# A change to a kernel

A Trainium2 kernel in raw Bass. Each change is traced through the code before it is run; then its result is given, and at the end why.

## The inputs

From the reference program:

~~~python
D_MODEL = 2048
BATCH = 1
SEQ = 256
DEPTH = 2
CHUNK = 64
EPS = 1e-6
NEG_INF = -1e30
RET_HEADS = 8
RET_DK = D_MODEL // 16
RET_DV = D_MODEL // 16
RET_QK = RET_HEADS * RET_DK
RET_WIDTH = RET_HEADS * RET_DV
ROPE_BASE = 10000.0
POOL_WIDTH = D_MODEL - RET_WIDTH
POOL_WINDOWS = (2, 4, 8, 16)
POOL_GROUPS = len(POOL_WINDOWS)
POOL_GROUP_DIM = POOL_WIDTH // POOL_GROUPS
ATTN_HEADS = 32
KV_HEADS = 4
HEAD_DIM = D_MODEL // ATTN_HEADS
WINDOW = 128
WINDOW_CHUNKS = WINDOW // CHUNK
D_FF = 4 * D_MODEL
EVEN_IN = 2 * RET_QK + 2 * RET_WIDTH + POOL_WIDTH
ODD_IN = (ATTN_HEADS + 2 * KV_HEADS) * HEAD_DIM
N_EVEN = (DEPTH + 1) // 2
N_ODD = DEPTH // 2
kernel_name = "hybrid_retention_pool_swa_trunk"
_drawn_inputs = setup_inputs
def setup_inputs(seed: int = 0) -> dict:
    key = jax.random.key(seed)
    ks = jax.random.split(key, 16)
    f32 = jnp.float32
    nrm = lambda k, shape, scale: (jax.random.normal(k, shape, f32) * scale)
    return {
        "x": nrm(ks[0], (BATCH, SEQ, D_MODEL), 1.0),
        "mix_norm": 1.0 + nrm(ks[1], (DEPTH, D_MODEL), 0.05),
        "mlp_norm": 1.0 + nrm(ks[2], (DEPTH, D_MODEL), 0.05),
        "w1": nrm(ks[3], (DEPTH, D_MODEL, D_FF), D_MODEL ** -0.5),
        "w2": nrm(ks[4], (DEPTH, D_FF, D_MODEL), D_FF ** -0.5),
        "rp_w_in": nrm(ks[5], (N_EVEN, D_MODEL, EVEN_IN), D_MODEL ** -0.5),
        "pool_w": nrm(ks[6], (N_EVEN, POOL_GROUPS, POOL_GROUP_DIM, POOL_GROUP_DIM), POOL_GROUP_DIM ** -0.5),
        "pool_scale": 1.0 + nrm(ks[7], (N_EVEN, POOL_WIDTH), 0.1),
        "rp_w_out": nrm(ks[8], (N_EVEN, D_MODEL, D_MODEL), D_MODEL ** -0.5),
        "attn_w_qkv": nrm(ks[9], (N_ODD, D_MODEL, ODD_IN), D_MODEL ** -0.5),
        "attn_b_qkv": nrm(ks[10], (N_ODD, ODD_IN), 0.02),
        "attn_sinks": nrm(ks[11], (N_ODD, ATTN_HEADS), 0.5),
        "attn_w_o": nrm(ks[12], (N_ODD, D_MODEL, D_MODEL), D_MODEL ** -0.5),
        "attn_b_o": nrm(ks[13], (N_ODD, D_MODEL), 0.02),
        "final_norm": 1.0 + nrm(ks[14], (D_MODEL,), 0.05),
    }
def setup_inputs(seed=0):
    import zlib
    import numpy as np
    out = dict(_drawn_inputs(seed))
    spreads = {}
    factors = {'attn_b_qkv': 5.333, 'attn_sinks': 8.0, 'attn_b_o': 4.639}
    for name, (base, spread) in spreads.items():
        noise = np.random.default_rng([zlib.crc32(name.encode()), seed]).standard_normal(out[name].shape)
        drawn = base * np.exp(spread * noise) if base else spread * noise
        out[name] = __import__('jax').numpy.asarray(drawn.astype(out[name].dtype))
    for name, factor in factors.items():
        out[name] = (out[name] * factor).astype(out[name].dtype)
    return out
~~~

## The kernel

This version passes the check below. Parts that the changes do not touch are left out, as marked.

~~~python
from contextlib import ExitStack
import numpy as np
import concourse.bass as bass
from concourse import mybir
F32 = mybir.dt.float32
F32R = mybir.dt.float32r
ACT = mybir.ActivationFunctionType
ALU = mybir.AluOpType
AX_X = mybir.AxisListType.X
P = 128
D = 2048
S = 256
EPS = 1e-6
NEG_INF = -1e30
TT = S // P
KT = D // P
COLS = 512
# ... lines 18 to 20 left out
G4 = D // COLS
CHUNK = 64
HEADS, DK = 8, 128
# ... lines 24 to 26 left out
KV, HD = 4, 64
# ... lines 28 to 31 left out
N_QKV = N_MLP0 + 2 * D_FF // COLS
N_WO = N_QKV + 5
N_MLP1 = N_WO + G4
N_END = N_MLP1 + 2 * D_FF // COLS
# ... lines 36 to 48 left out
def build_program(nc, x, gains, w1, w2, w_in, pool_w, pool_gain, w_out, w_qkv, b_qkv, sink_cols, w_o, b_o,
                  final_gain, ident_c, rotary_c, decay_c, window_c, out):
    with ExitStack() as ctx:
        def sb(name, shape, dt=F32):
            return ctx.enter_context(nc.sbuf_tensor(name, shape, dt))
        def sem(name):
            return ctx.enter_context(nc.semaphore(name))
        raw = sb("raw", [P, SLABS, SK, COLS])
        w_hi = sb("w_hi", [P, RING, SK, COLS], F32R)
        w_lo = sb("w_lo", [P, RING, SK, COLS], F32R)
        xs = sb("xs", [P, TT, D])
        a_hi = sb("a_hi", [P, KT, S], F32R)
        a_lo = sb("a_lo", [P, KT, S], F32R)
        b_hi = sb("b_hi", [P, KT, S], F32R)
        b_lo = sb("b_lo", [P, KT, S], F32R)
        z = sb("z", [P, TT, COLS])
        zr = sb("zr", [P, TT, COLS])
        junk = sb("junk", [P, COLS])
        ident = sb("ident", [P, P])
        gain = sb("gain", [P, 4, KT])
        pool_g = sb("pool_g", [P, 8])
        sinks = sb("sinks", [P, 4 * KV])
        sumsq = sb("sumsq", [P, 5, TT * G4])
        meansq = sb("meansq", [P, 5, TT])
# ... lines 73 to 79 stand in the diff
            n = int(np.prod(shape))
            v = scratch[:, off[0]:off[0] + n]
            off[0] += n
            if len(shape) == 2:
                v = v.rearrange("p (a b) -> p a b", a=shape[0])
            if len(shape) == 3:
                v = v.rearrange("p (a b c) -> p a b c", a=shape[0], b=shape[1])
            return v
        r_qT = part(4, S)
        r_kT = part(4, S)
        r_o = part(TT, 1024)
        decay = part(HEADS, S)
        window = part(4, 2 * P + TAIL)
        pool_m = part(4, 2, PG)
        trig = part(TT, 2, DK // 2)
        r_p = part(2, S + P)
        diffT = part(4, S)
        rot = part(TT, 4, DK // 2)
        off[0] = 0
        bias = part(2560)
        bo = part(D)
# ... lines 101 to 112 stand in the diff
        const_in = sem("const_in")
        mixer_in = sem("mixer_in")
        final_in = sem("final_in")
        hi_done = sem("hi_done")
        lo_done = sem("lo_done")
        slab_done = sem("slab_done")
        evac_done = sem("evac_done")
        post_done = sem("post_done")
        t_full = sem("t_full")
        t_free = sem("t_free")
        op_hi = sem("op_hi")
        aux_full = sem("aux_full")
        aux_free = sem("aux_free")
        sumsq_done = sem("sumsq_done")
        mean_done = sem("mean_done")
        rms_done = sem("rms_done")
        rstd_done = sem("rstd_done")
        p_done = sem("p_done")
        p_used = sem("p_used")
        o_out = sem("o_out")
        o_centred = sem("o_centred")
# ... lines 134 to 142 stand in the diff
        out_sent = sem("out_sent")
        block = ctx.enter_context(nc.Block())
        def acc_of(n, t):
            return acc[:, bass.ds((n % 2) * (2 * COLS) + t * COLS, COLS)] if not isinstance(n, int) \
                else acc[:, (n % 2) * 2 * COLS + t * COLS:(n % 2) * 2 * COLS + (t + 1) * COLS]
        def cols(t, start, size):
            return t[:, :, start:start + size] if isinstance(start, int) else t[:, :, bass.ds(start, size)]
        def rows(t, start, size):
            return t[:, start:start + size, :] if isinstance(start, int) else t[:, bass.ds(start, size), :]
        @block.sync
        def _(sp):
            def load(n, w, row, col, turn=0):
                for s in range(SLABS):
                    if isinstance(n, int) and n == 0 and s % 2 == 0:
                        c = slice(s // 2 * COLS, (s // 2 + 1) * COLS)
# ... lines 158 to 162 left out
                    cc = slice(col, col + COLS) if isinstance(col, int) else bass.ds(col, COLS)
# ... lines 164 to 167 left out
            for g in range(G4):
                load(g + N_OUT, w_out, 0, g * COLS, turn=SLABS // 2)
            def mlp(layer, n0):
                with sp.Fori(0, 4) as q:
                    with sp.Fori(0, G4) as g:
                        load(q * 8 + g + n0, w1[layer], 0, q * D + g * COLS)
                    with sp.Fori(0, G4) as g:
                        load(q * 8 + g + (n0 + 4), w2[layer], q * D, g * COLS)
            mlp(0, N_MLP0)
            load(N_QKV, w_qkv, 0, D)
            for g in range(G4):
                load(g + (N_QKV + 1), w_qkv, 0, g * COLS)
            for g in range(G4):
                load(g + N_WO, w_o, 0, g * COLS)
# ... lines 182 to 189 left out
        def _(pool):
            for dst, src in ((trig, rotary_c), (decay, decay_c),
                             (window, window_c), (pool_g[:], pool_gain), (sinks[:], sink_cols)):
# ... lines 193 to 195 left out
            pool.dma_start(bias, b_qkv.partition_broadcast(P)).then_inc(mixer_in, 16)
# ... lines 197 to 200 left out
            for t in range(TT):
                last = pool.tensor_tensor(xs[:, t, :], xs[:, t, :], bo, ALU.add)
            last.then_inc(bo_added, 1)
            pool.wait_ge(post_done, posts(N_WO - 1))
            pool.dma_start(fin_gain, final_gain.partition_broadcast(P)).then_inc(final_in, 16)
        @block.tensor
        def _(pe):
# ... lines 208 to 252 left out
            def scores(h2, U, kq_ready):
                pe.wait_ge(t_free, kq_ready)
                if U:
                    pe.wait_ge(aux_free, U)
                for i in range(2):
                    h = 2 * h2 + i
                    pe.matmul(aux[i][:, 0:S], r_kT[:, h, 0:P], r_qT[:, h, :], start=True, stop=True)
                    pe.matmul(aux[i][:, S:S + P], r_kT[:, h, P:S], r_qT[:, h, P:S],
                              start=True, stop=True).then_inc(aux_full, 1)
            def values(h2, Hd):
# ... lines 263 to 274 left out
            def retention(n, T, U, Hd):
                def first():
                    scores(0, U, T)
                def second():
# ... lines 279 to 284 left out
            def pooling(n, T, U):
                def differences():
                    pe.wait_ge(evac_done, n)
                    if U:
                        pe.wait_ge(aux_free, U)
                    for c in range(4):
                        g = 2 * (n - 7) + c // 2
                        d = aux[c // 2][:, (c % 2) * S:(c % 2 + 1) * S]
# ... lines 293 to 297 left out
                        if c % 2:
                            mm.then_inc(aux_full, 1)
                def mapped():
                    pe.wait_ge(aux_free, U + 2)
# ... lines 302 to 310 left out
            for n in range(1, N_IN):
# ... lines 312 to 317 left out
                elif n in (7, 8):
                    after = pooling(n, T, U)
                    T, U = T + 2, U + 2
# ... lines 321 to 352 left out
            def attention(n, g, T, U):
                def scores(two):
                    pe.wait_ge(aux_free, U + 2 * two)
                    for side in range(2):
                        rows_ = slice(side * HD, (side + 1) * HD)
                        for a in range(2):
                            for c in range(2):
                                chunk = 2 * two + c
                                win = (0, 0, 1, 2)[chunk]
                                o = (2 * a + c) * P
                                mm = pe.matmul(aux[side][:, o:o + P], a_qT[rows_, 4 * a + chunk, :],
                                               a_kT[rows_, g, win, :], start=True, stop=True)
                        mm.then_inc(aux_full, 1)
# ... lines 366 to 373 stand in the diff
                def values(two):
                    T1 = T + 4 + 3 * two
                    pe.wait_ge(t_free, T1)
                    for c in range(2):
                        chunk = 2 * two + c
                        win = (0, 0, 1, 2)[chunk]
                        o = tb[0].rearrange("p (k t) -> p k t", k=4)[:, :, c * CHUNK:(c + 1) * CHUNK]
                        for side in range(2):
                            v = v_pad[:, win * KV + g, (1 - side) * HD:(1 - side) * HD + P]
                            pr = probT[:, 4 * side:4 * side + 4, :].rearrange("p (a c) r -> p a c r", c=2)[:, :, c, :]
                            mm = pe.matmul(o, v, pr, start=(side == 0), stop=(side == 1))
                    mm.then_inc(t_full, 1)
                def run(*steps):
                    return lambda: [f(i) for f, i in steps]
                def queries():
                    transposes(T, z_tile, post_done, posts(n - 1))
                def scores0():
# ... lines 391 to 403 stand in the diff
                steps, later = attention(n, g, T, U)
                after = {s: (lambda fs: lambda: [f() for f in fs])(late.get(s, []) + steps.get(s, [])) for s in range(SLABS)}
                late = later
                if n < N_WO:
                    group(n, a_hi, a_lo, after)
                else:
                    group(n, b_hi, b_lo, after, need(T + 8))
                T, U = T + 8, U + 4
            wide(N_WO, b_hi, b_lo, T, 2)
# ... lines 413 to 415 left out
        def _(act):
# ... lines 417 to 425 left out
            def evac(n, func=ACT.Copy, norm=None):
                def run():
                    act.wait_ge(slab_done, SLABS * n)
                    if norm is not None:
                        act.wait_ge(rstd_done, norm + 1)
                    if not isinstance(n, int) or n >= 2:
                        act.wait_ge(post_done, posts(n - 2))
                    for t in range(TT):
                        s = 1.0 if norm is None else rstd[:, norm, t:t + 1]
                        last = act.activation(z[:, t, :], acc_of(n - 1, t), func, scale=s)
                    last.then_inc(evac_done, 1)
                return run
            def split(T, H, hi, kt, scales=None, halves=2):
                def run():
                    for b in range(halves):
                        act.wait_ge(t_full, T + b + 1)
                        if scales is None:
                            last = act.copy(rows(hi, kt + 2 * b, 2), tb[b].rearrange("p (k t) -> p k t", k=2))
                        else:
                            for k in range(2):
                                last = act.activation(rows(hi, kt + 2 * b + k, 1), tb[b][:, k * S:(k + 1) * S]
                                                      .rearrange("p (k t) -> p k t", k=1), ACT.Identity,
                                                      scale=scales(2 * b + k))
                        last.then_inc(op_hi, 1)
                return run
            def squares(norm, g, src, ready, value):
                def run():
                    for t in range(TT):
                        act.drain()
                        if t == 0:
                            act.wait_ge(ready, value)
                        s = t * G4 + g
                        s = sumsq[:, norm, s:s + 1] if isinstance(s, int) else sumsq[:, norm, bass.ds(s, 1)]
                        last = act.activation(junk[:], src(t), ACT.Square, accum_out=s)
                    act.drain().then_inc(sumsq_done, 1)
                return run
            def root(norm):
                def run():
                    act.wait_ge(mean_done, norm + 1)
                    act.activation(rms[:, norm, :], meansq[:, norm, :], ACT.Sqrt).then_inc(rms_done, 1)
# ... lines 466 to 477 left out
                def run():
                    for b in range(2):
                        act.wait_ge(t_full, T + b + 1)
                        act.copy(dst[:, 2 * b:2 * b + 2, :], tb[b].rearrange("p (k t) -> p k t", k=2)) \
                           .then_inc(t_free, 1)
                return run
            def results(T, half):
                def run():
                    act.wait_ge(t_full, T + 2)
                    for t in range(TT):
                        act.copy(r_o[:, t, half * COLS:(half + 1) * COLS], tb[t][:]).then_inc(t_free, 1)
                    act.drain().then_inc(o_out, 1)
                return run
            def deviations(half):
                def run():
                    act.wait_ge(o_centred, half + 1)
                    for t in range(TT):
                        last = act.activation(diffT[:, 2 * t:2 * t + 2, :].rearrange("p a b -> p (a b)"),
                                              r_o[:, t, half * COLS:(half + 1) * COLS], ACT.Square)
                    last.then_inc(o_square, 1)
                return run
            def o_root(half):
                def run():
                    act.wait_ge(o_var, half + 1)
                    act.activation(stat[:, 2, :], stat[:, 1, :], ACT.Sqrt).then_inc(o_std, 1)
                return run
            def differences(U):
                def run():
                    for b in range(2):
                        act.wait_ge(aux_full, U + b + 1)
                        act.copy(diffT[:, 2 * b:2 * b + 2, :], aux[b].rearrange("p (k t) -> p k t", k=2)) \
                           .then_inc(aux_free, 1)
                return run
            U = 0
            for n in range(N_IN):
                after = {}
                if n == 0:
                    after = {2 * j - 1: [split(2 * j, 2 * j, a_hi, 4 * j, gain_of(0, j))] for j in range(1, G4)}
                    for g, slot in enumerate((4, 6, 6, 7)):
                        after[slot] = after.get(slot, []) + [
                            squares(0, g, lambda t, g=g: xs[:, t, g * COLS:(g + 1) * COLS], x_in[g], 16)]
                elif n in (1, 2, 4, 5):
                    after = {2: [evac(n, ACT.Identity, 0)], 5: [copies(T, r_qT if n in (1, 4) else r_kT)]}
# ... lines 521 to 526 left out
                elif n in (3, 6):
                    after = {2: [evac(n, ACT.Identity, 0)], 7: [results(T, n // 6)]}
                    T, U = T + 2, U + 4
                elif n in (7, 8):
                    after = {2: [evac(n, ACT.Identity, 0)], 4: [differences(U)],
# ... lines 532 to 535 left out
                    T, H, U = T + 2, H + 2, U + 2
                elif n == 9:
                    after = {2: [evac(n, ACT.Silu, 0)], 4: [split(T, H, b_hi, 8)]}
                    T, H = T + 2, H + 2
                group(n, after)
            group(N_OUT, {2: [evac(N_OUT, ACT.Silu, 0)], 4: [split(T, H, b_hi, 12)]})
            T, H = T + 2, H + 2
            def x_post(n, norm, layer, g, T, H):
                return {2: [evac(n)],
# ... lines 545 to 553 left out
            def f_post(n, norm, g, T, H):
                return {2: [evac(n, ACT.Relu, norm)], 4: [split(T, H, b_hi, g * 4)]}
            def mlp(n0, norm, layer, next_norm, T, H):
                group(n0, last_x_post(n0, norm, layer, T, H))
                T, H = T + 2, H + 2
                with act.Fori(0, 3) as q:
# ... lines 560 to 564 left out
                    with act.Fori(0, 3) as i:
                        n = q * 8 + i + (n0 + 5)
                        group(n, {2: [evac(n)]})
                    n = q * 8 + (n0 + 8)
                    group(n, {2: [evac(n)]})
# ... lines 570 to 582 left out
            def keys(T):
                def run():
                    for b in range(2):
                        act.wait_ge(t_full, T + b + 1)
                        src = tb[b].rearrange("p (g t) -> p g t", g=2)
                        dst = a_kT[:, 2 * b:2 * b + 2, :, :]
                        act.copy(dst[:, :, 0, :], src[:, :, 0:P])
                        act.copy(dst[:, :, 2, :], src[:, :, P:S])
                        act.copy(dst[:, :, 1, 0:CHUNK], src[:, :, 2 * CHUNK:3 * CHUNK])
                        act.copy(dst[:, :, 1, CHUNK:P], src[:, :, CHUNK:2 * CHUNK])
                        act.drain().then_inc(t_free, 1)
# ... lines 594 to 611 stand in the diff
                        act.copy(probT[:, 4 * side:4 * side + 4, :], tb[side].rearrange("p (k t) -> p k t", k=4)) \
                           .then_inc(t_free, 1)
                def result(two):
# ... lines 615 to 633 stand in the diff
            with act.Fori(0, 3) as i:
                n = i + (n1 + 1)
                group(n, {2: [evac(n)], 3: [squares(4, i, lambda t: z[:, t, :], post_done, posts(n - 1))]})
            evac(N_END)()
            squares(4, 3, lambda t: z[:, t, :], post_done, posts(N_END - 1))()
            root(4)()
            act.wait_ge(rstd_done, 5)
            for h in range(2):
                c = slice(h * (D // 2), (h + 1) * (D // 2))
                act.activation(xs[:, 1, c], xs[:, 1, c], ACT.Copy, scale=rstd[:, 4, 1:2]).then_inc(out_ready1, 1)
        @block.vector
        def _(dve):
            def group(n, after):
                for s in range(SLABS):
                    dve.wait_ge(hi_done, SLABS * n + (s + 1))
                    dve.tensor_tensor(w_lo[:, s % RING, :, :], raw[:, s, :, :],
                                      w_hi[:, s % RING, :, :].bitcast(F32), ALU.subtract).then_inc(lo_done, 1)
# ... lines 651 to 653 left out
            def split(H, hi, lo, kt, scales=None):
                def run():
                    for b in range(2):
                        dve.wait_ge(op_hi, H + b + 1)
                        if scales is None:
                            last = dve.tensor_tensor(rows(lo, kt + 2 * b, 2), tb[b].rearrange("p (k t) -> p k t", k=2),
                                                     rows(hi, kt + 2 * b, 2).bitcast(F32), ALU.subtract)
                        else:
                            for k in range(2):
                                last = dve.scalar_tensor_tensor(
                                    out=rows(lo, kt + 2 * b + k, 1),
                                    in0=tb[b][:, k * S:(k + 1) * S].rearrange("p (k t) -> p k t", k=1),
                                    scalar=scales(2 * b + k), in1=rows(hi, kt + 2 * b + k, 1).bitcast(F32),
                                    op0=ALU.mult, op1=ALU.subtract)
                        last.then_inc(t_free, 1)
# ... lines 669 to 674 left out
            def mean(norm):
                def run():
                    dve.wait_ge(sumsq_done, G4 * (norm + 1))
                    dve.tensor_reduce(meansq[:, norm, :], sumsq[:, norm, :].rearrange("p (t g) -> p t g", g=G4),
                                      AX_X, ALU.add)
                    dve.drain()
                    dve.tensor_scalar(meansq[:, norm, :], meansq[:, norm, :], 1.0 / D, EPS, ALU.mult, ALU.add) \
                       .then_inc(mean_done, 1)
                return run
            def inverse(norm):
                def run():
                    dve.wait_ge(rms_done, norm + 1)
                    dve.reciprocal(rstd[:, norm, :], rms[:, norm, :]).then_inc(rstd_done, 1)
# ... lines 688 to 691 left out
            def rotate(n):
                def run():
                    dve.wait_ge(evac_done, n)
                    half = DK // 2
                    src = [z[:].rearrange("p t (h d) -> p t h d", h=4)[:, :, :, i * half:(i + 1) * half] for i in (0, 1)]
                    dst = [zr[:].rearrange("p t (h d) -> p t h d", h=4)[:, :, :, i * half:(i + 1) * half] for i in (0, 1)]
                    cos, sin = (trig[:, :, i, :].unsqueeze(2).broadcast_to([P, TT, 4, half]) for i in (0, 1))
                    dve.tensor_tensor(dst[0], src[0], cos, ALU.mult)
                    dve.tensor_tensor(rot, src[1], sin, ALU.mult)
                    dve.tensor_tensor(dst[1], src[0], sin, ALU.mult)
                    dve.drain()
                    dve.tensor_tensor(dst[0], dst[0], rot, ALU.subtract)
                    dve.drain()
                    dve.tensor_tensor(rot, src[1], cos, ALU.mult)
                    dve.drain()
                    dve.tensor_tensor(dst[1], dst[1], rot, ALU.add)
                    dve.drain().then_inc(post_done, 1)
                return run
            def decays(half, h2, U):
                def run():
                    for i in range(2):
                        h = 4 * half + 2 * h2 + i
                        dve.wait_ge(aux_full, U + i + 1)
                        if h2 == 1:
                            dve.wait_ge(p_used, 3 * half + i + 1)
                        dve.tensor_tensor(r_p[:, i, 0:S], aux[i][:, 0:S], decay[:, h, :], ALU.mult)
                        dve.tensor_tensor(r_p[:, i, S:S + P], aux[i][:, S:S + P], decay[:, h, 0:P], ALU.mult) \
                           .then_inc(aux_free, 1)
                        dve.drain().then_inc(p_done, 1)
# ... lines 721 to 726 left out
            def centre(half):
                def run():
                    o = heads_of(half)
                    dve.wait_ge(o_out, half + 1)
                    dve.tensor_reduce(per_head(0), o, AX_X, ALU.add)
                    dve.drain()
                    dve.tensor_scalar(stat[:, 0, :], stat[:, 0, :], 1.0 / DK, None, ALU.mult)
                    dve.drain()
                    dve.tensor_tensor(o, o, per_head(0).unsqueeze(3).broadcast_to([P, TT, 4, DK]), ALU.subtract) \
                       .then_inc(o_centred, 1)
                return run
            def variance(half):
                def run():
                    dve.wait_ge(o_square, half + 1)
                    sq = diffT.rearrange("p (t a) (h d) -> p t a h d", t=TT, h=2)
                    dve.tensor_reduce(stat[:, 1, :], diffT.rearrange("p a (h d) -> p (a h) d", h=2), AX_X, ALU.add)
                    dve.drain()
                    dve.tensor_scalar(stat[:, 1, :], stat[:, 1, :], 1.0 / DK, EPS, ALU.mult, ALU.add) \
                       .then_inc(o_var, 1)
                return run
            def scale(half):
                def run():
                    o = heads_of(half)
                    dve.wait_ge(o_std, half + 1)
                    dve.reciprocal(stat[:, 3, :], stat[:, 2, :])
                    dve.drain()
                    dve.tensor_tensor(o, o, per_head(3).unsqueeze(3).broadcast_to([P, TT, 4, DK]), ALU.mult)
                return run
            def gate(n, half):
                def run():
                    dve.wait_ge(evac_done, n)
                    dve.drain()
                    dve.tensor_tensor(z[:], z[:], r_o[:, :, half * COLS:(half + 1) * COLS], ALU.mult) \
                       .then_inc(post_done, 1)
                return run
            U = 0
# ... lines 763 to 791 left out
            def x_add(n, g, keep):
                def run():
                    dve.wait_ge(evac_done, n)
                    xg = cols(xs, g * COLS, COLS)
                    add = dve.tensor_tensor(xg, xg, z[:], ALU.add)
                    if not keep:
                        add.then_inc(post_done, 1)
                        return
                    dve.drain()
                    dve.tensor_copy(z[:], xg).then_inc(post_done, 1)
# ... lines 802 to 812 left out
            def f_post(n, g, H):
                def square():
                    dve.wait_ge(evac_done, n)
                    dve.tensor_tensor(z[:], z[:], z[:], ALU.mult).then_inc(post_done, 1)
# ... lines 817 to 833 left out
                    n = i + (n1 + 1)
                    group(n, f_post(n, i, i * 2 + H))
                group(n1 + 4, f_post(n1 + 4, 3, H + 6))
                return n1 + 4, H + 8
            x_posts(N_OUT, 1, H)
            H += 6
            n1, H = mlp(N_MLP0, 1, 1, H)
            x_posts(n1, 2, H)
# ... lines 842 to 847 stand in the diff
            H += 2
            def keys_values():
                dve.wait_ge(evac_done, N_QKV + 1)
                dve.wait_ge(mixer_in, 32)
                kd = zr[:].rearrange("p t (g u d) -> p t g u d", g=KV, u=2)
                for t in range(TT):
                    k = z[:, t, 0:KV * HD].rearrange("p (g d) -> p g d", g=KV)
                    for u in range(2):
                        dve.tensor_tensor(kd[:, t, :, u, :], k, bias[:, D:D + 256].rearrange("p (g d) -> p g d", g=KV),
                                          ALU.add)
                vb = bias[:, D + 256:D + 512].rearrange("p (g d) -> p g d", g=KV)
                for win, t, lo, hi in ((0, 0, 0, P), (2, 1, 0, P), (1, 1, 0, CHUNK), (1, 0, CHUNK, P)):
                    v = z[lo:hi, t, 256:512].rearrange("p (g d) -> p g d", g=KV)
# ... lines 861 to 918 stand in the diff
            n1, H = mlp(N_MLP1, 3, 3, H)
            dve.wait_ge(final_in, 16)
            def x_final(n, g):
                def run():
                    dve.wait_ge(evac_done, n)
                    xg = cols(xs, g * COLS, COLS)
                    dve.tensor_tensor(z[:], z[:], xg, ALU.add).then_inc(post_done, 1)
                    dve.wait_ge(post_done, posts(n - 1))
                    fg = fin_gain[:, bass.ds(g * COLS, COLS)] if not isinstance(g, int) else fin_gain[:, g * COLS:]
                    dve.tensor_tensor(xg, z[:], fg.unsqueeze(1).broadcast_to([P, TT, COLS]), ALU.mult)
# ... lines 929 to 934 left out
            dve.drain()
            for h in range(2):
                c = slice(h * (D // 2), (h + 1) * (D // 2))
                dve.tensor_scalar(xs[:, 0, c], xs[:, 0, c], rstd[:, 4, 0:1], None, ALU.mult).then_inc(out_ready0, 1)
def rotary_table():
    half = DK // 2
    inv_freq = (np.float32(10000.0) ** (-np.arange(half, dtype=np.float32) / np.float32(half))).astype(np.float32)
    ang = np.arange(S, dtype=np.float32)[:, None] * inv_freq[None, :]
    t = np.stack([np.cos(ang), np.sin(ang)], axis=1)
    return np.ascontiguousarray(t.reshape(TT, P, 2, half).transpose(1, 0, 2, 3).astype(np.float32))
def decay_table():
    g = 1.0 - 2.0 ** (-5.0 - np.arange(HEADS))[:, None, None]
    j, i = np.arange(P)[:, None], np.arange(P)[None, :]
    same = np.where(j // CHUNK <= i // CHUNK, g ** np.abs(i - j), 0.0)
    later = g ** (P + i - j)
    t = np.concatenate([same, later], axis=2) * DK ** -0.5
# ... lines 951 to 958 left out
def kernel(x, mix_norm, mlp_norm, w1, w2, rp_w_in, pool_w, pool_scale, rp_w_out,
# ... lines 960 to 962 left out
    a = {k: np.asarray(v) for k, v in dict(
        x=x, mix_norm=mix_norm, mlp_norm=mlp_norm, w1=w1, w2=w2, w_in=rp_w_in, pool_w=pool_w,
        pool_scale=pool_scale, w_out=rp_w_out, w_qkv=attn_w_qkv, b_qkv=attn_b_qkv, sinks=attn_sinks,
# ... lines 966 to 969 left out
    s = a["sinks"][0].reshape(KV, 2, 2, 2).transpose(2, 0, 3, 1).reshape(2, 4 * KV)
# ... lines 971 to 986 left out
~~~

## The check

Each version is built for the chip and then run in the instruction-level simulator with its race detector on. The run must end, and the outputs must be finite and agree with the reference within bounds. A version can fail by a data race, a semaphore race, a deadlock, NaN or inf, wrong values, a read of memory that it has not written, or a refusal by the build. The simulator fills memory that was never written with NaN and refuses most reads of bytes that still belong to an earlier tile.

## Change 1, to the kernel above

~~~diff
--- before.py
+++ after.py
@@ -73,7 +73,8 @@
         rms = sb("rms", [P, 5, TT])
         rstd = sb("rstd", [P, 5, TT])
         stat = sb("stat", [P, 4, 8])
-        soft = sb("soft", [P, 2, 4, 4])
+        minus_sinks = sb("minus_sinks", [P, 4 * KV])
+        soft = sb("soft", [P, 2, 5, 8])
         scratch = sb("scratch", [P, 12560])
         off = [0]
         def part(*shape):
@@ -101,12 +102,13 @@
         a_kT = part(KV, 3, P)
         v_pad = part(3 * KV, 3 * HD)
         a_qT = part(2 * 4, P)
-        e_buf = part(4 * 4, P + 1)
+        e_buf = part(4 * 4, P)
         probT = part(2 * 4, P)
         fin_gain = bias[:, 0:D]
         acc = ctx.enter_context(nc.psum_tensor("acc", [P, 4 * COLS], F32))
         tb = [ctx.enter_context(nc.psum_tensor(f"tb{i}", [P, COLS], F32)) for i in range(2)]
-        aux = [ctx.enter_context(nc.psum_tensor(f"aux{i}", [P, COLS], F32)) for i in range(2)]
+        aux_both = ctx.enter_context(nc.psum_tensor("aux_both", [P, 2 * COLS], F32))
+        aux = [aux_both[:, i * COLS:(i + 1) * COLS] for i in range(2)]
         raw_in = [sem(f"raw_in{i}") for i in range(SLABS)]
         x_in = [sem(f"x_in{i}") for i in range(G4)]
         first_in = sem("first_in")
@@ -134,9 +136,9 @@
         o_square = sem("o_square")
         o_var = sem("o_var")
         o_std = sem("o_std")
-        e_in = sem("e_in")
-        e_exp = sem("e_exp")
-        e_prob = sem("e_prob")
+        max_done = sem("max_done")
+        exp_done = sem("exp_done")
+        prob_done = sem("prob_done")
         bo_added = sem("bo_added")
         out_ready0 = sem("out_ready0")
         out_ready1 = sem("out_ready1")
@@ -366,8 +368,8 @@
                 def probs(two):
                     T1 = T + 2 + 3 * two
                     pe.wait_ge(t_free, T1)
+                    pe.wait_ge(prob_done, 2 * g + two + 1)
                     for side in range(2):
-                        pe.wait_ge(e_prob, U + 2 * two + side + 1 - U_ATT)
                         for i in range(4):
                             mm = pe.transpose(tb[side][:, i * P:(i + 1) * P], e_buf[:, 8 * two + 4 * side + i, 0:P], ident[:])
                         mm.then_inc(t_full, 1)
@@ -391,13 +393,13 @@
                     pe.wait_ge(t_free, T + 2)
                     scores(0)
                 if n == N_WO:
-                    return {1: [queries], 2: [scores0], 3: [run((scores, 1))], 4: [run((probs, 0))],
+                    return {0: [queries], 1: [scores0], 3: [run((scores, 1))], 4: [run((probs, 0))],
                             5: [run((values, 0), (probs, 1), (values, 1))]}, {}
-                return {1: [queries], 2: [scores0], 4: [run((scores, 1))], 6: [run((probs, 0))], 7: [run((values, 0))]}, \
-                    {0: [run((probs, 1))], 1: [run((values, 1))]}
+                return {1: [queries], 2: [scores0], 4: [run((scores, 1))], 5: [run((probs, 0))],
+                        6: [run((values, 0))], 7: [run((probs, 1))]}, {0: [run((values, 1))]}
             group(N_QKV + 1, a_hi, a_lo, {2: lambda: transposes(T, zr_tile, post_done, posts(N_QKV))})
             T += 2
-            U = U_ATT = 12
+            U = 12
             late = {}
             for g in range(KV):
                 n = N_QKV + 2 + g
@@ -594,18 +596,20 @@
                 return run
             group(N_QKV + 1, {2: [evac(N_QKV + 1, ACT.Identity, 2)], 5: [keys(T)]})
             T += 2
-            U = 0
-            def attention(n, g, T, H, U):
+            def attention(n, g, T, H):
                 def queries():
                     for b in range(2):
                         act.wait_ge(t_full, T + b + 1)
                         act.mul(a_qT[:, 4 * b:4 * b + 4, :].rearrange("p c (k q) -> p k c q", k=2),
                                 tb[b].rearrange("p (k c q) -> p k c q", k=2, c=4), HD ** -0.5).then_inc(t_free, 1)
                 def exps(two):
-                    for side in range(2):
-                        act.wait_ge(e_in, U + 2 * two + side + 1)
-                        e = e_buf[:, 8 * two + 4 * side:8 * two + 4 * side + 4, :]
-                        act.activation(e, e, ACT.Exp).then_inc(e_exp, 1)
+                    act.wait_ge(max_done, 2 * g + two + 1)
+                    act.activation(soft[:, two, 2, :], soft[:, two, 2, :], ACT.Exp)
+                    for i in range(8):
+                        last = act.activation(e_buf[:, 8 * two + i, :], aux_both[:, i * P:(i + 1) * P], ACT.Exp,
+                                              bias=soft[:, two, 1, i:i + 1], accum_out=soft[:, two, 3, i:i + 1])
+                    last.then_inc(aux_free, 2)
+                    act.drain().then_inc(exp_done, 1)
                 def probs(two):
                     for side in range(2):
                         act.wait_ge(t_full, T + 2 + 3 * two + side + 1)
@@ -615,19 +619,20 @@
                     act.wait_ge(t_full, T + 4 + 3 * two + 1)
                     act.copy(b_hi[:, 4 * g:4 * g + 4, two * P:(two + 1) * P],
                              tb[0].rearrange("p (k t) -> p k t", k=4)).then_inc(op_hi, 1)
-                first, last = [lambda: exps(0)], [lambda: probs(1)]
-                second, half = [lambda: exps(1)], [lambda: result(0)]
                 if n == N_WO:
-                    return {2: [evac(n, ACT.Identity, 2)], 3: [queries], 4: first, 5: second + [lambda: probs(0)],
-                            6: half, 7: last + [lambda: result(1)]}, {}
-                return {2: [evac(n, ACT.Identity, 2)], 3: [queries], 4: first, 6: second, 7: [lambda: probs(0)]}, \
-                    {0: half, 1: last, 2: [lambda: result(1)]}
+                    return {2: [evac(n, ACT.Identity, 2), queries], 4: [lambda: exps(0)], 6: [lambda: exps(1)],
+                            7: [lambda: probs(0), lambda: result(0), lambda: probs(1), lambda: result(1)]}, {}
+                late = {0: [lambda: exps(1), lambda: probs(0)], 1: [lambda: result(0)], 2: [lambda: probs(1)],
+                        3: [lambda: result(1)]}
+                if n == N_WO - 1:
+                    late = {0: late[0], 1: late[1] + late[2], 2: late[3]}
+                return {2: [evac(n, ACT.Identity, 2)], 4: [queries], 6: [lambda: exps(0)]}, late
             late = {}
             for g in range(KV):
                 n = N_QKV + 2 + g
-                steps, later = attention(n, g, T, H, U)
+                steps, later = attention(n, g, T, H)
                 group(n, {s: late.get(s, []) + steps.get(s, []) for s in range(SLABS)})
-                T, H, U, late = T + 8, H + 2, U + 4, later
+                T, H, late = T + 8, H + 2, later
             x_posts(N_WO, 3, 3, T, H)
             T, H = T + 6, H + 6
             n1, T, H = mlp(N_MLP1, 3, 3, 4, T, H)
@@ -842,6 +847,7 @@
             H += 6
             def zeros():
                 dve.memset(v_pad, 0.0)
+                dve.tensor_scalar(minus_sinks[:], sinks[:], -1.0, None, ALU.mult)
             after = last_x_post(N_QKV, 2, 2, H)
             after[1] = [zeros]
             group(N_QKV, after)
@@ -861,58 +867,53 @@
                     last = dve.tensor_tensor(v_pad[lo:hi, win * KV:(win + 1) * KV, HD:2 * HD], v, vb[lo:hi], ALU.add)
                 dve.drain().then_inc(post_done, 1)
             group(N_QKV + 1, {2: [keys_values]})
-            def attention(n, g, H, U):
+            def attention(n, g, H):
                 def queries():
                     dve.wait_ge(evac_done, n)
                     b = bias[:, g * COLS:(g + 1) * COLS].unsqueeze(1).broadcast_to([P, TT, COLS])
                     dve.tensor_tensor(z[:], z[:], b, ALU.add).then_inc(post_done, 1)
-                def softmax(two):
-                    for side in range(2):
-                        u = U + 2 * two + side
-                        s4 = aux[side].rearrange("p (k l) -> p k l", k=4)
-                        e = e_buf[:, 8 * two + 4 * side:8 * two + 4 * side + 4, :]
-                        sink = sinks[:, 4 * g + 2 * side:4 * g + 2 * side + 2].unsqueeze(2).broadcast_to([P, 2, 2])
-                        top, m = soft[:, side, 0, :], soft[:, side, 1, :]
-                        m22 = m.rearrange("p (a c) -> p a c", a=2)
-                        dve.wait_ge(aux_full, 12 + u + 1)
-                        if two == 0:
-                            dve.memset(s4.rearrange("p (a c) l -> p a c l", c=2)[:, :, 0, CHUNK:P], NEG_INF)
-                            dve.drain()
-                        dve.tensor_reduce(top, s4, AX_X, ALU.max)
+                def maxima(two):
+                    scores = aux_both.rearrange("p (k l) -> p k l", k=8)
+                    top, minus_m, sink_term = (soft[:, two, i, :] for i in range(3))
+                    dve.wait_ge(aux_full, 12 + 4 * g + 2 * two + 2)
+                    if two == 0:
+                        dve.memset(scores.rearrange("p (a c) l -> p a c l", c=2)[:, :, 0, CHUNK:P], NEG_INF)
                         dve.drain()
-                        dve.tensor_tensor(m22, top.rearrange("p (a c) -> p a c", a=2), sink, ALU.max)
-                        dve.drain()
-                        dve.tensor_tensor(e[:, :, P:P + 1].rearrange("p (a c) l -> p a (c l)", a=2), sink, m22, ALU.subtract)
-                        dve.tensor_tensor(e[:, :, 0:P], s4, m.unsqueeze(2).broadcast_to([P, 4, P]), ALU.subtract) \
-                           .then_inc(aux_free, 1)
-                        dve.drain().then_inc(e_in, 1)
-                    for side in range(2):
-                        u = U + 2 * two + side
-                        e = e_buf[:, 8 * two + 4 * side:8 * two + 4 * side + 4, :]
-                        total, inv = soft[:, side, 2, :], soft[:, side, 3, :]
-                        dve.wait_ge(e_exp, u + 1)
-                        dve.tensor_reduce(total, e, AX_X, ALU.add)
-                        dve.drain()
-                        dve.reciprocal(inv, total)
-                        dve.drain()
-                        dve.tensor_tensor(e[:, :, 0:P], e[:, :, 0:P], inv.unsqueeze(2).broadcast_to([P, 4, P]),
-                                          ALU.mult).then_inc(e_prob, 1)
+                    dve.tensor_reduce(top, scores, AX_X, ALU.max)
+                    dve.drain()
+                    per_chunk = [v[:, 4 * g:4 * g + 4].unsqueeze(2).broadcast_to([P, 4, 2]) for v in (sinks, minus_sinks)]
+                    top, minus_m, sink_term = (v.rearrange("p (a c) -> p a c", c=2) for v in (top, minus_m, sink_term))
+                    dve.scalar_tensor_tensor(out=minus_m, in0=top, scalar=-1.0, in1=per_chunk[1],
+                                             op0=ALU.mult, op1=ALU.min)
+                    dve.drain()
+                    dve.tensor_tensor(sink_term, minus_m, per_chunk[0], ALU.add).then_inc(max_done, 1)
+                def probabilities(two):
+                    e = e_buf[:, 8 * two:8 * two + 8, :]
+                    sink_term, total, inv = (soft[:, two, i, :] for i in (2, 3, 4))
+                    dve.wait_ge(exp_done, 2 * g + two + 1)
+                    dve.tensor_tensor(total, total, sink_term, ALU.add)
+                    dve.drain()
+                    dve.reciprocal(inv, total)
+                    dve.drain()
+                    dve.tensor_tensor(e, e, inv.unsqueeze(2).broadcast_to([P, 8, P]), ALU.mult).then_inc(prob_done, 1)
                 def result(two):
                     dve.wait_ge(op_hi, H + two + 1)
                     tok = slice(two * P, (two + 1) * P)
                     dve.tensor_tensor(b_lo[:, 4 * g:4 * g + 4, tok], tb[0].rearrange("p (k t) -> p k t", k=4),
                                       b_hi[:, 4 * g:4 * g + 4, tok].bitcast(F32), ALU.subtract).then_inc(t_free, 1)
+                def run(f, two):
+                    return lambda: f(two)
                 if n == N_WO:
-                    return {2: [queries], 4: [lambda: softmax(0)], 5: [lambda: softmax(1)],
-                            6: [lambda: result(0)], 7: [lambda: result(1)]}, {}
-                return {2: [queries], 4: [lambda: softmax(0)], 6: [lambda: softmax(1)]}, \
-                    {0: [lambda: result(0)], 2: [lambda: result(1)]}
-            U, late = 0, {}
+                    return {2: [queries], 4: [run(maxima, 0)], 5: [run(probabilities, 0)], 6: [run(maxima, 1)],
+                            7: [run(probabilities, 1), run(result, 0), run(result, 1)]}, {}
+                return {2: [queries], 5: [run(maxima, 0)], 7: [run(probabilities, 0), run(maxima, 1)]}, \
+                    {1: [run(probabilities, 1), run(result, 0)], 2 if n == N_WO - 1 else 3: [run(result, 1)]}
+            late = {}
             for g in range(KV):
                 n = N_QKV + 2 + g
-                steps, later = attention(n, g, H, U)
+                steps, later = attention(n, g, H)
                 group(n, {s: late.get(s, []) + steps.get(s, []) for s in range(SLABS)})
-                H, U, late = H + 2, U + 4, later
+                H, late = H + 2, later
             dve.wait_ge(bo_added, 1)
             x_posts(N_WO, 3, H)
             H += 6
~~~

### Trace

1. The hunks, in order.
- Allocation: `soft` becomes `[P, 2, 5, 8]`, `minus_sinks` `[P, 16]` is new.
- `e_buf` rows shrink from P+1 to P; `aux0`/`aux1` become halves of `aux_both` `[P, 1024]`.
- Semaphores `e_in`, `e_exp`, `e_prob` become `max_done`, `exp_done`, `prob_done`.
- PE `probs` waits once on `prob_done`; the PE slot tables move; `U_ATT` goes.
- ACT `exps` now reads PSUM with a bias and an accumulator, and frees aux by 2; ACT slots move.
- DVE `zeros` gains the negation of `sinks`; `softmax` becomes `maxima` and `probabilities`; DVE slots move.

2. Space. SBUF grows by (80−32)·4 + 64 = 256 bytes per partition. Known tensors: raw 8 slabs of 2×512 (32768, taking SLABS=8 and SK=2 from the slot numbers), xs 16384, a/b 65536, z and zr 8192, junk 2048, ident 512, small tables about 1200, scratch 50240: about 176.8 KB, plus RING·8192. RING is left out; at 4 the sum is about 209.6 KB against about 212,800 bytes. The total cannot be formed exactly, but the growth is small. Scratch now uses 2560+2048+1536+2304+1024+2048+1024 = 12544 of 12560. PSUM stays 4+2+2 banks.

3. Do the aux views stay legal? `aux[i]` is 512 fp32 columns, one bank each, so each matmul output stays in one bank. `maxima` reads 8×128 across two banks; the Trainium skill's advanced-details page allows one instruction to read several PSUM banks. The memset is fp32, a 4-byte dtype, as this PSUM write must be. Each ACT read of `i * P` stays in one bank. Legal.

4. Is the new algebra right? Scores lie at `o = (2 * a + c) * P` in side's half, so index k = 4·side+2a+c. `per_chunk` takes sinks 4g..4g+3 = (side, a), repeated over c: the old `4 * g + 2 * side` layout. `minus_m` = min(−top, −sink) = −max. `sink_term` = sink − max. ACT gives exp(score − max) and its row sum, plus exp(sink_term) added by DVE. Masked columns give exp(−1e30)=0. The transposes of 0:P see normalised e. The values agree.

5. Who writes `minus_sinks` first? `zeros` at group N_QKV, slot 1, before any `maxima`; `keys_values` drains in between. Its source `sinks` comes by DMA in the same loop as `trig` and `decay`, which DVE uses earlier; the exact wait is in left-out lines, so no fault is shown.

6. Same-engine hazards on DVE. `tensor_reduce(top...)`, drain, `minus_m`, drain, `sink_term`. The memset is drained before the reduce. In `probabilities`: add, drain, reciprocal, drain, multiply. Each read-after-write has its drain.

7. ACT `exps`. It waits `max_done` ≥ 2g+two+1; DVE produces in order (0,0)=1, (0,1)=2, ..., (3,1)=8. `minus_m` was drained before that increment. Eight activations write distinct `e_buf` rows and distinct `soft[:, two, 3, i]`, so no write-after-write arises. Does the accumulator overwrite? `squares` writes each `sumsq` column without a visible clear and gets separate sums, so each instruction starts its own sum. `act.drain().then_inc(exp_done, 1)` covers the sums, e and exp(sink_term).

8. `last.then_inc(aux_free, 2)`. The skill overview says compute semaphores step by 1; its wording contrasts with DMA's 16, and no printed line shows a refusal. PE waits `U + 2 * two` with U=12, +4 per group: 12, 14, 16, ..., 26. One increment by 2 meets these exactly. ACT is a strict FIFO, so the eighth activation's completion follows the other seven reads. DVE's reads ended before `max_done`. Aux reuse is ordered, and no bank is touched by two engines unordered.

9. Reuse of `soft`. DVE rewrites rows 0-2 in (g+1, two) after its own `probabilities(g, two)`, which waited for ACT's drain. ACT rewrites row 3 only after `max_done` of g+1, later on DVE than the reciprocal. Closed.

10. Reuse of `e_buf` and `probT`. ACT `exps(g+1, 0)` stands at slot 6, after `probs(g, 0)` at slot 0, which waited for the PE transposes via `t_full`. `exps(g+1, 1)` follows `probs(g, 1)` likewise. `probs(1)` overwrites `probT` after the `t_full` of transposes issued behind `values(0)`, and matmuls finish in order.

11. `tb` counts per group: queries +2, probs0 +4, values0 +5, probs1 +7, values1 +8. ACT and DVE waits (T+3, T+4, T+5, T+6, T+7, T+8) match; `t_free` waits T+2, T+4, T+5, T+7 match their producers. The moved probs1 at slot 7 waits T+5, from DVE `result(0)`.

12. Deadlock, middle group, in slab numbers (next group starts at 8), PE waiting on whom:
- scores0 at 2 on ACT queries at 4.
- scores1 at 4 on ACT exps0 at 6, itself on DVE maxima0 at 5.
- probs0 at 5 on DVE 7.
- values0 at 6 on ACT probs0 at 8; exps1 before it needs maxima1 at DVE 7, fed by PE 4.
- probs1 at 7 on DVE 9, which needs exps1 (ACT 8) and result0 (ACT 9).
- values1 at 8 on ACT probs1 at 10.
- queries at 9 on DVE bias at 10 and result1 at 11.
ACT and DVE never lead PE by more than two slabs. `evac` at ACT 10 waits only for slabs 0-7, finished by then. With a step run after its own slab, RING ≥ 2 suffices; RING and the group bodies are left out, so the bound cannot be settled further.

13. Group N_WO−1 into N_WO. ACT: slot 0 exps1, probs0; slot 1 result0, probs1; slot 2 result1, evac, queries. DVE: slot 1 probabilities1, result0; slot 2 result1, bias. PE: slot 0 values1 (needs ACT slot 1), then queries (needs DVE slot 2, and result1). `probs(1)` on ACT follows result0 in the same slot, while DVE slot 1 only needs that result0: no cycle. ACT queries then gets PE slot 0's transposes, and PE scores0 at 1 gets ACT 2.

14. Rest of N_WO. PE 3 on ACT 4 (DVE maxima0 at 4). PE 4 on DVE 5. DVE maxima1 at 6 and ACT exps1 at 6 have PE 3's scores. PE 5: values0 on ACT probs0 at 7, probs1 on DVE 7 (probabilities1, then result0), values1 on ACT probs1 at 7. ACT's list probs0, result0, probs1, result1 matches. The lead is two again. Slabs 6 and 7 consume rows 12-15 after these steps; `need(T + 8)` waits for the final result.

15. Leftovers. ACT `U`, DVE `U` and `U_ATT` have no shown later use. `late` inside ACT `attention` is local. The conditional dict key parses.

16. Weighing. No race, count error or certain deadlock emerged. The riskiest new access is ACT's PSUM read in `exps` beside DVE and PE, closed by `max_done` and by `last.then_inc(aux_free, 2)`. The remaining risk is the two-slab lead against the unseen RING. The forecast is a pass.

Verdict before the run: it passes the check (chance of passing: 80 in 100).

### Result

The version passed the check.

## Why change 1 passed

A near version deadlocked:

~~~text
DeadlockException: Deadlock detected!
simulate(): machine quiescent with 46 timeline(s) still parked — deadlock:
  core 0 I-4296: parked on SemWait { wait: SyncWait { sync_type: semaphore, id: 122, ant_name: Some("t_free"), wait_mode: sem_ge_imm, wait_value: Some(102), wait_reg: None }, receive_overhead_ns: 29 }
  core 0 I-4314: parked on DeviceA
~~~

From that version to this one:

~~~diff
--- before.py
+++ after.py
@@ -623,7 +623,9 @@
                     return {2: [evac(n, ACT.Identity, 2), queries], 4: [lambda: exps(0)], 6: [lambda: exps(1)],
                             7: [lambda: probs(0), lambda: result(0), lambda: probs(1), lambda: result(1)]}, {}
-                return {2: [evac(n, ACT.Identity, 2)], 4: [queries], 6: [lambda: exps(0)]}, \
-                    {0: [lambda: exps(1), lambda: probs(0)], 1: [lambda: result(0)], 2: [lambda: probs(1)],
-                     3: [lambda: result(1)]}
+                late = {0: [lambda: exps(1), lambda: probs(0)], 1: [lambda: result(0)], 2: [lambda: probs(1)],
+                        3: [lambda: result(1)]}
+                if n == N_WO - 1:
+                    late = {0: late[0], 1: late[1] + late[2], 2: late[3]}
+                return {2: [evac(n, ACT.Identity, 2)], 4: [queries], 6: [lambda: exps(0)]}, late
             late = {}
             for g in range(KV):
@@ -906,5 +908,5 @@
                             7: [run(probabilities, 1), run(result, 0), run(result, 1)]}, {}
                 return {2: [queries], 5: [run(maxima, 0)], 7: [run(probabilities, 0), run(maxima, 1)]}, \
-                    {1: [run(probabilities, 1), run(result, 0)], 3: [run(result, 1)]}
+                    {1: [run(probabilities, 1), run(result, 0)], 2 if n == N_WO - 1 else 3: [run(result, 1)]}
             late = {}
             for g in range(KV):
~~~

It most easily breaks where group `N_WO - 1` runs its late steps inside group `N_WO`. Group `N_WO` is tighter than the others: PE transposes its queries at slot 0, and ACT runs `2: [evac(n, ACT.Identity, 2), queries]`.

In the near version ACT's `result(1)` of the previous group stood at late slot 3. `late.get(s, []) + steps.get(s, [])` kept it in slot 3, after the `queries` of slot 2. That makes a ring, by the code:
- ACT `queries` waits on `t_full` for PE's query transposes.
- Those transposes reuse `tb`, so they need the last `t_free`, which DVE `result(1)` gives.
- DVE `result(1)` waits on `op_hi` from ACT `result(1)`, which is queued behind `queries`.

The message shows a wait parked on `t_free` at 102, likely PE's transposes; it is cut off before it says what the others wait for.

The version here has `late = {0: late[0], 1: late[1] + late[2], 2: late[3]}`, so `result(1)` comes before `evac` and `queries` in slot 2. DVE's `2 if n == N_WO - 1 else 3` moves its half likewise. In middle groups, slot 3 already precedes ACT's `queries` at slot 4.

The rule, from the code: a step that frees `tb`, or that the freeing step waits for, must come before any step on the same engine that waits for the next use of `tb`.

The trace in hindsight. Step 13 decided it: it lists ACT slot 2 as "result1, evac, queries" and notes that PE's queries need result1. It does not show the ring that the other order would make.

Step 12 is false in "`evac` at ACT 10 waits only for slabs 0-7": `evac` also waits on `rstd_done` (with a norm) and on `post_done` at `posts(n - 2)`. Step 11 is false in giving DVE waits among T+3 to T+8: those `t_full` waits are ACT's, and DVE's `result` waits on `op_hi` at `H + two + 1`. Step 10 is false for group `N_WO` in placing `exps(g+1, 0)` at slot 6: there it stands at slot 4, still after `probs(g, 0)` at slot 0.

Steps 2, 12 and 14 rest partly on left-out lines: `RING`, the group bodies and `need`. The pass settles those doubts for the simulator, as it does the SBUF total.

On step 8, the simulator accepted `then_inc(aux_free, 2)`, while the skill overview says compute semaphores step by 1; the chip is not run.

To carry over. When late steps of one software-pipelined group are merged into a following group with a tighter slot table, check on each engine that the step leading to a buffer's release comes before the step that waits for that buffer's next contents.
